# A change to a kernel

A Trainium2 kernel in raw Bass. Each change is traced through the code before it is run; then its result is given, and at the end why.

## The inputs

From the reference program:

~~~python
D_MODEL = 1024
BATCH = 1
SEQ = 256
DEPTH = 1
HEAD_DIM = 64
NSA_HEADS = D_MODEL // (2 * HEAD_DIM)
NSA_KV_GROUPS = max(1, NSA_HEADS // 4)
NSA_HPG = NSA_HEADS // NSA_KV_GROUPS
NSA_CMP_LEN = 32
NSA_CMP_STRIDE = 16
NSA_CMP_HID = 128
NSA_SEL_BLOCK = 64
NSA_SEL_TOP = 16
NSA_WINDOW = 512
NSA_Q_CHUNK = 64
MOBA_HEADS = D_MODEL // (2 * HEAD_DIM)
MOBA_BLOCK = 256
MOBA_TOP = 3
MOBA_Q_CHUNK = 32
N_EXPERTS = 32
TOP_K = 4
D_FF = 1024
SWIGLU_LIMIT = 7.0
SWIGLU_ALPHA = 1.702
MOE_BLOCK = 128
EPS = 1e-6
NEG = -1e30
FORCE_SCORE = 1e4
NSA_W = NSA_HEADS * HEAD_DIM
NSA_KV_W = NSA_KV_GROUPS * HEAD_DIM
MOBA_W = MOBA_HEADS * HEAD_DIM
MIX_W = NSA_W + MOBA_W
IN_WIDTHS = (NSA_W, NSA_KV_W, NSA_KV_W, NSA_KV_W, NSA_KV_W, NSA_KV_W, NSA_KV_W,
             3 * NSA_HEADS, MOBA_W, MOBA_W, MOBA_W)
IN_W = sum(IN_WIDTHS)
_gather_blocks = jax.vmap(jax.vmap(lambda blocks, idx: blocks[idx]))
DEPTH_2 = 2
N_META = 16
N_MIXERS = 2
SB_HEADS = 16
Q_BLOCK = 128
LRU_BLOCKS = 8
def setup_inputs(seed=0):
    out = dict(first_inputs(seed))
    for name, value in second_inputs(seed + 1).items():
        if name != "x":
            out[name + "_2"] = value
    return out
def setup_inputs(seed=0):
    import zlib
    import numpy as np
    out = dict(_drawn_inputs(seed))
    spreads = {}
    factors = {'ada_b': 2.932,
     'ln1_g': 8.0,
     'ln2_g': 4.435,
     'nsa_q_gain': 8.0,
     'nsa_k_gain': 8.0,
     'nsa_cmp_pos': 3.545,
     'moba_q_gain': 8.0,
     'moba_k_gain': 8.0,
     'router_b': 3.46,
     'exp_b1': 8.0,
     'exp_b2': 42.502,
     'norm_mix_2': 3.074,
     'lru_conv_b_2': 49.584,
     'lru_b_rg_2': 200.0,
     'lru_b_ig_2': 163.539,
     'norm_final_2': 23.533,
     'norm_mlp_2': 6.531}
    for name, (base, spread) in spreads.items():
        noise = np.random.default_rng([zlib.crc32(name.encode()), seed]).standard_normal(out[name].shape)
        drawn = base * np.exp(spread * noise) if base else spread * noise
        out[name] = jnp.asarray(drawn.astype(out[name].dtype))
    for name, factor in factors.items():
        out[name] = (out[name] * factor).astype(out[name].dtype)
    return out
~~~

## The kernel

This version passes the check below. Parts that the changes do not touch are left out, as marked.

~~~python
from contextlib import ExitStack
import numpy as np
import concourse.bass as bass
from concourse import mybir
F32 = mybir.dt.float32
BF16 = mybir.dt.bfloat16
I32 = mybir.dt.int32
ALU = mybir.AluOpType
ACT = mybir.ActivationFunctionType
AX = mybir.AxisListType
ds = bass.ds
P = 128
D = 1024
C = D // P
T = 256
META = 16
TT = META + T
DH = 64
EXPERTS = 32
# ... lines 20 to 28 left out
RING = 4
SLOT = 4096
ARENA = 32544
# ... lines 32 to 34 left out
HEAD_NORMS = {0: (0, 8, 0), 1: (Z_KS, 2, 8), 2: (Z_KW, 2, 10), 3: (Z_QM, 8, 12), 4: (Z_KM, 8, 20)}
HEAD_STATS = 28
A_LOADS = ([("mod", 0, 0), ("mod", 0, 1), ("in", 0, 0), ("mod", 0, 2), ("mod", 0, 3)]
           + [("in", 0, c) for c in range(1, 6)] + [("cmp", 0, 0)]
           + [("ada", group, k) for group in (1, 2) for k in range(4)] + [("wout", 0, h) for h in range(2)])
A_CMP, A_N = A_LOADS.index(("cmp", 0, 0)), len(A_LOADS)
MOD_BANK, MOD_TURN_BANK = (6, 7, 7), (5, 7, 7)
B_LOADS = ([("qkv", 0, c) for c in range(6)] + [("wo", 0, c) for c in range(2)]
# ... lines 43 to 45 left out
B_QKV, B_WO, B_UP0, B_DOWN0, B_LIN, B_GATES, B_LIN3, B_LOUT, B_UP1, B_DOWN1 = 0, 6, 8, 16, 24, 27, 28, 29, 31, 39
# ... lines 47 to 49 left out
PIECE = 512
MAX_PASSES = EXPERTS + T * TOP_K // CAP - 1
PC_C, PC_ADAB, PC_LN1, PC_LN2, PC_CONVW = 0, 8, 56, 64, 72
PC_CONVB, PC_BRG, PC_BIG, PC_LAM, PC_NMIX, PC_NMLP, PC_NFIN, PC_GAIN, PC_POS = 128, 136, 144, 152, 160, 176, 192, 200, 204
PARAM_ROWS = (104, 108)
PARAMS = ([("ada_b", 8, 48), ("ln1_g", 56, 8), ("ln2_g", 64, 8), ("lru_conv_w_2", 72, 32)],
          [("lru_conv_b_2", 0, 8), ("lru_b_rg_2", 8, 8), ("lru_b_ig_2", 16, 8), ("lru_lambda_2", 24, 8),
           ("norm_mix_2", 32, 16), ("norm_mlp_2", 48, 16), ("norm_final_2", 64, 8),
           ("nsa_cmp_pos", 76, 32)])
GAINS = ("nsa_q_gain", "nsa_k_gain", "moba_q_gain", "moba_k_gain")
M_SH1, M_SC1, M_G1, M_SH2, M_SC2, M_G2 = 0, 8, 16, 24, 32, 40
N_QKV, N_WO, N_UP0, N_DOWN0, N_LIN, N_GIN, N_GATE, N_LOUT, N_UP1, N_DOWN1 = 0, 24, 32, 64, 72, 80, 81, 104, 112, 144
# ... lines 62 to 65 left out
def slot_amounts(loads, first, amount):
    amount, out = list(amount), []
# ... lines 68 to 72 left out
A_AT, A_AMOUNT = slot_amounts(A_LOADS, 0, [0] * RING)
B_AT, _ = slot_amounts(B_LOADS, A_N, [n + 16 * EXPERTS for n in A_AMOUNT])
def a_freed(n):
    kind, layer, c = A_LOADS[n]
    if (kind, c) == ("in", 0):
        return "in_first", 1
    return {"mod": ("mod_parts", c + 1), "ada": ("mod_parts", 4 * layer + c + 1), "in": ("z_done", 2 * (c + 1)),
# ... lines 80 to 91 stand in the diff
        return "chunk_done", N_GIN1 - 1 + 4 * (c - 1)
    first = {"qkv": N_QKV, "wo": N_WO, "lin": N_LIN, "lout": N_LOUT, "up": (N_UP0, N_UP1)[layer]}[kind]
    return "chunk_done", first + 4 * (c + 1)
# ... lines 95 to 101 left out
    def link(self, ins):
        ins.then_inc(self.sem, 1)
        self.n += 1
        self.eng.wait_ge(self.sem, self.base + self.n)
class Area:
    def __init__(self, arena, at=0):
        self.arena, self.at = arena, at
    def take(self, *shape, dt=F32):
        size = int(np.prod(shape))
        words = size if dt in (F32, I32) else (size + 1) // 2
        part = self.arena[:, self.at:self.at + words]
        self.at += words
        assert self.at <= ARENA, self.at
        if dt != F32:
            part = part.bitcast(dt)
        names = "abcd"[:len(shape)]
        if len(shape) > 1:
            part = part.rearrange(f"p ({' '.join(names)}) -> p {' '.join(names)}",
                                  **{n: s for n, s in zip(names[1:], shape[1:])})
        return part
class Memory:
    def __init__(self, nc, ctx):
        def sb(name, shape, dt=F32):
            return ctx.enter_context(nc.sbuf_tensor(name, shape, dt))
        self.ring = sb("ring", [P, RING, SLOT])
        self.xT = sb("xT", [P, C, TT])
        self.hn = sb("hn", [P, C, TT])
        self.sq = sb("sq", [P, C, TT])
        self.rstd = sb("rstd", [P, TT])
        self.root = sb("root", [P, TT])
        self.prm = sb("prm", [P, 256])
        self.modT = sb("modT", [P, 48])
        self.ident = sb("ident", [P, P])
        self.ones = sb("ones", [P, P])
        self.eps = sb("eps", [P, 1])
# ... lines 137 to 142 left out
        self.ps = ctx.enter_context(nc.psum_tensor("ps", [P, 8, 512], F32))
        arena = sb("arena", [P, ARENA])
# ... lines 145 to 158 left out
        self.bias = a.take(4, SCORES)
# ... lines 160 to 174 left out
        self.hid = a.take(P)
        self.hid2 = a.take(P)
        self.hidT = a.take(P)
        self.cw2 = a.take(2, DH)
        self.kcn = a.take(2, DH)
        self.kcz = a.take(2, 16)
        self.cstat = a.take(8)
        self.cs = a.take(16, 16)
        self.ce = a.take(16, 16)
        self.cmx = a.take(4, 16)
        self.fac = a.take(3, 8)
        self.sums = a.take(3, 4)
# ... lines 187 to 202 left out
        def spare(tile):
            return tile[:].rearrange("p c t -> p (c t)")
# ... lines 205 to 228 left out
        self.column = a.take(2)
# ... lines 230 to 234 left out
        self.index = a.take(EXPERTS)
# ... lines 236 to 255 left out
        self.sp = a.take(2, 2, 432)
# ... lines 257 to 259 left out
        self.bmask = a.take(432, dt=BF16)
# ... lines 261 to 267 stand in the diff
        self.rec = a.take(C, TT + 4)
# ... lines 269 to 272 left out
        self.am = a.take(C, TT)
# ... lines 274 to 282 stand in the diff
prm_turned prm_ready sig_ready cond_ready x_turned x_placed squared norm_summed root_ready
# ... lines 284 to 291 stand in the diff
logits_done top_ready gate_exp picked weights_ready ranks_done w_turned w_placed h2_turned h2_placed
# ... lines 293 to 296 left out
b_root b_rstd b_squared b_summed_up b_h_ready b_relu
# ... lines 298 to 305 stand in the diff
        self.sem = {name: ctx.enter_context(nc.semaphore(name)) for name in SEMAPHORES}
        self.loaded = [ctx.enter_context(nc.semaphore(f"loaded{s}")) for s in range(RING)]
# ... lines 308 to 312 left out
def program_sync(nc, sp, m, s, a):
    def slot(n):
# ... lines 315 to 349 left out
        for q, (rows, words, width, src) in enumerate(source(*load_of)):
# ... lines 351 to 354 left out
        name, value = signal
# ... lines 356 to 367 left out
    for n, load_of in enumerate(A_LOADS):
# ... lines 369 to 395 left out
        last = sp.value_load(m.lasts[0:1, expert - 1:expert], min_val=0, max_val=MAX_PASSES - 1)
# ... lines 397 to 422 left out
        last = sp.value_load(m.lasts[0:1, ds(expert - 1, 1)], min_val=0, max_val=MAX_PASSES - 1)
# ... lines 424 to 434 left out
    with sp.Fori(begin, EXPERTS) as expert:
        load_expert(expert)
    sp.wait_ge(s["w1_parts"], passes * 4)
    for n, load_of in enumerate(B_LOADS):
# ... lines 439 to 444 stand in the diff
    link = chain.link
    link(g.memset(m.ident[:], 0.0))
    link(g.affine_select(out=m.ident[:], in_=m.ident[:], pattern=[[-1, P]], compare_op=ALU.not_equal,
                         fill=1.0, base=0, channel_multiplier=1))
    link(g.memset(m.ones[:], 1.0))
    link(g.memset(m.eps[:], EPS))
# ... lines 451 to 456 left out
    link(g.affine_select(out=m.dist[:, 0:P], in_=m.dist[:, 0:P], pattern=[[-1, P]], compare_op=ALU.is_ge,
                         fill=FAR, base=0, channel_multiplier=1))
    link(g.affine_select(out=m.dist[:, P:384], in_=m.dist[:, P:384], pattern=[[-1, 2 * P]],
                         compare_op=ALU.is_ge, fill=FAR, base=P, channel_multiplier=1))
    link(g.iota(m.cdist, pattern=[[P, 2], [-16, 16]], base=-15, channel_multiplier=1,
                allow_small_or_imprecise_dtypes=True))
    link(g.tensor_scalar(m.cdist, m.cdist, -0.5, None, ALU.add))
    link(g.affine_select(out=m.cdist, in_=m.cdist, pattern=[[P, 2], [-16, 16]], compare_op=ALU.is_ge,
                         fill=FAR, base=-31, channel_multiplier=1))
    link(g.memset(m.cmask, 1.0))
    link(g.affine_select(out=m.cmask, in_=m.cmask, pattern=[[P, 2], [0, 8], [-16, 16]],
                         compare_op=ALU.is_ge, fill=0.0, base=-31, channel_multiplier=1))
# ... lines 469 to 487 left out
    for half in range(2):
# ... lines 489 to 510 left out
        for at, n, f in ((0, 256, 0), (256, P, 2)):
# ... lines 512 to 518 left out
    link(g.affine_select(out=m.upper, in_=m.upper, pattern=[[1, P]], compare_op=ALU.is_gt, fill=0.0,
                         base=0, channel_multiplier=-1))
    link(g.iota(m.slots.rearrange("p (d n) -> p d n", d=2), pattern=[[0, 2], [1, CAP]], base=1,
                channel_multiplier=0, allow_small_or_imprecise_dtypes=True))
    link(g.iota(m.index, pattern=[[1, EXPERTS]], base=0, channel_multiplier=0,
                allow_small_or_imprecise_dtypes=True))
    link(g.iota(m.rowno, pattern=[[0, 1]], base=0, channel_multiplier=1,
                allow_small_or_imprecise_dtypes=True))
# ... lines 527 to 530 left out
        link(g.affine_select(out=part, in_=part, pattern=[[-1, EXPERTS]], compare_op=ALU.is_equal,
                             fill=0.0, base=0, channel_multiplier=1))
# ... lines 533 to 541 left out
        last = pool.value_load(m.lasts[0:1, expert - 1:expert], min_val=0, max_val=MAX_PASSES - 1)
        name, value = pass_freed(last, 0)
# ... lines 544 to 549 left out
        for at in range(0, words, PIECE):
# ... lines 551 to 556 left out
    link(g.affine_select(out=m.lower, in_=m.lower, pattern=[[-1, P]], compare_op=ALU.is_ge, fill=0.0,
                         base=0, channel_multiplier=1))
    link(g.memset(m.mones, -1.0))
    link(g.memset(m.identb, 0.0))
    link(g.affine_select(out=m.identb, in_=m.identb, pattern=[[-1, P]], compare_op=ALU.not_equal,
                         fill=1.0, base=0, channel_multiplier=1))
    link(g.memset(m.bmask, 0.0))
    for at, n in ((0, TT), (TT, TT - P), (2 * TT - P, META)):
        part = m.bmask[:, at:at + n]
        link(g.affine_select(out=part, in_=part, pattern=[[1, n]], compare_op=ALU.is_gt, fill=NEG,
                             base=0, channel_multiplier=-1))
    link(g.memset(m.vtok[:, 2, :], 0.0))
    g.memset(m.za[:, 0, 0, 0:1], 0.0).then_inc(s["b_consts"], 1)
    def sum_squares(number, chunks):
        lo = first_token(number)
        for c in range(1, chunks):
            pool.wait_ge(s["b_squared"], C * number + c + 1)
            add = g.tensor_tensor(m.sq[:, 0, lo:TT], m.sq[:, 0, lo:TT], m.sq[:, c, lo:TT], ALU.add)
            if c < chunks - 1:
                link(add)
        add.then_inc(s["b_summed_up"], 1)
# ... lines 578 to 584 stand in the diff
    return (0, u // 2, u % 2) if u < 8 else (1, u - 8, None)
def program_tensor(nc, pe, m, s, a):
    mm, turn = nc.tensor.matmul, nc.tensor.transpose
    ident = m.ident[:]
    bank = m.bank
    def a_slot(n):
        r, amount = A_AT[n]
        pe.wait_ge(s.loaded[r], amount)
        return m.ring[:, r, :]
    def b_slot(n):
        r, amount = B_AT[n]
        pe.wait_ge(s.loaded[r], amount)
        return m.ring[:, r, :].rearrange("p (k n) -> p k n", n=512)
# ... lines 598 to 609 left out
    def sum_squares(signal, base, out, lo, per):
        for c in range(C):
            if c % per == 0:
                pe.wait_ge(s[signal], base + c // per + 1)
            last = mm(out, m.ones[:], m.sq[:, c, lo:TT], start=(c == 0), stop=(c == C - 1))
        last.then_inc(s["norm_summed"], 1)
# ... lines 616 to 713 left out
    for n, at in enumerate((Z_KS, Z_KW)):
# ... lines 715 to 736 left out
                      start=(k == 0), stop=(k == 15))
# ... lines 738 to 746 stand in the diff
                  start=True, stop=True)
# ... lines 748 to 754 stand in the diff
        for i in range(4):
            at = 32 * (4 * t + i)
            last = mm(bank(1)[:, at:at + 32], m.qT[:, 0, i, P * t:P * t + P], m.kcz, start=True, stop=True)
    last.then_inc(s["cmp_scored"], 1)
# ... lines 759 to 761 left out
    def score(u):
        q, i, _ = unit_of(u)
        b = 2 * (u % 2)
        keys, rows = keys_of(u), (slice(0, 64), slice(64, 128))
        for at, n, q0 in ((0, 256, P), (256, P, 0)):
# ... lines 767 to 770 left out
    def flip(u):
        q, i, branch = unit_of(u)
        pr = probs_of(m, u)
        for h in range(2):
            t1, t0 = pr[:, 384 * h:384 * h + 256], pr[:, 384 * h + 256:384 * h + 384]
# ... lines 776 to 800 left out
    def shift_terms():
# ... lines 802 to 805 left out
        mm(bank(1)[:, 0:EXPERTS], m.ones[:], m.sh_in, start=False, stop=True).then_inc(s["sh_made"], 1)
        pe.wait_ge(s["diag_ready"], 1)
        for h in range(2):
            last = mm(bank(3)[64 * h:64 * h + 64, :], m.ones[:, 0:64], m.diag[:, 4 * h:4 * h + 4, :], start=True,
# ... lines 810 to 812 left out
    pe.wait_ge(s["turned_dve"], 4)
# ... lines 814 to 820 stand in the diff
        if u == 0:
            modulation_half(1, 4)
            modulation_half(1, 5)
        elif u < 3:
            modulation_half(1, 5 + u)
        elif u == 3:
# ... lines 827 to 836 left out
        if 2 <= u < UNITS + 2:
# ... lines 838 to 844 stand in the diff
            q, i, branch = unit_of(w_u)
# ... lines 846 to 874 left out
        for _ in range(count):
            mm(bank(1)[:, 0:T], ident, m.xT[:, 0, META:TT], start=True, stop=True)
    def token_sums(c, first):
        for t in range(2):
            last = mm(bank(1 + t)[:, 0:1], m.sq[:, c, META + P * t:META + P * t + P], m.ones[:, 0:1], start=first,
                      stop=not first)
        return last
# ... lines 882 to 889 left out
        last = logit_parts(c)
# ... lines 891 to 896 left out
        last = mm(bank(3)[:, EXPERTS * t:EXPERTS * t + EXPERTS], m.part[:, P * t:P * t + P], m.eye4, start=True,
                  stop=True)
# ... lines 899 to 995 left out
        for half in range(2):
# ... lines 997 to 1015 left out
    def dense(n0, load, act, lo=0, waits=None, made=None):
# ... lines 1017 to 1027 left out
        lo = first_token(number)
# ... lines 1029 to 1056 left out
        for k0, keys, at in ((0, P, 0), (P, P, TT), (2 * P, META, 416)):
# ... lines 1058 to 1072 left out
        for part, (q0, at) in enumerate(((0, 0), (P, TT), (2 * P, 416))):
# ... lines 1074 to 1094 left out
    def mlp(layer, n_up, n_down, l_up, l_down, norm_number, relu_before):
        lo = first_token(norm_number)
# ... lines 1097 to 1102 stand in the diff
                w = b_slot(l_down + 4 * half + group)
                for q in range(4):
                    for k in range(C):
                        f = C * group + k
                        if half == 0 and q == 0:
                            pe.wait_ge(s["mlp_ready"], 32 * layer + f + 1)
                        last = mm(bank(4 * half + q)[:, lo:TT], w[:, k, P * q:P * q + P], m.mlp[:, f, lo:TT],
                                  start=(f == 0), stop=(f == 31))
                    if group == 3:
# ... lines 1112 to 1126 stand in the diff
              waits=projection_waits(2, c, "chunk_dve", 40))
    def gate_input(n):
        w = b_slot(B_LIN + 2 if n < 4 else B_LIN3)
        q = n % 4
        if n == 0:
            pe.wait_ge(s["chunk_dve"], 40 + 1)
        else:
            pe.wait_ge(s["r_ready"], C + n)
# ... lines 1135 to 1138 left out
    r, amount = B_AT[B_GATES]
# ... lines 1140 to 1154 left out
    for kh in range(2):
        for q in range(4):
            for k in range(4 * kh, 4 * kh + 4):
                if q == 0:
                    pe.wait_ge(s["lru_y"], k + 1)
                last = mm(bank((N_LOUT + q) % 8)[:, META:TT], w[:, k, P * q:P * q + P], m.hs[:, k, META:TT],
                          start=(k == 0), stop=(k == C - 1))
            if kh == 1:
# ... lines 1163 to 1178 stand in the diff
    bank = m.bank
    def copy(dst, src, name, scale=1.0):
        f(dst, src, ACT.Copy, scale=scale).then_inc(s[name], 1)
# ... lines 1182 to 1192 left out
    for v in range(12):
# ... lines 1194 to 1201 left out
        if t == 1 and c in HEAD_NORMS:
            _, heads, s0 = HEAD_NORMS[c]
            act.wait_ge(s["heads_ssq"], c + 1)
            f(m.hroot[:, :, s0:s0 + heads], m.ss[:, :, s0:s0 + heads], ACT.Sqrt, bias=m.eps[:],
              scale=1.0 / DH).then_inc(s["heads_root"], 1)
    act.wait_ge(s["z_copied"], 6)
    f(m.gates, m.z[:, :, Z_G:Z_G + 24], ACT.Sigmoid).then_inc(s["gates_ready"], 1)
    def queries(n, b, q, i0, gain):
        act.wait_ge(s["turned"], n + 1)
        f(m.qT[:, q, i0:i0 + 2, :], bank(b).rearrange("p (i t) -> p i t", i=2), ACT.Copy,
          scale=gain).then_inc(s["turned_act"], 1)
# ... lines 1213 to 1215 left out
    f(m.kA, bank(2).rearrange("p (b t) -> p b t", b=2), ACT.Copy,
      scale=m.prm[:, PC_GAIN + 1:PC_GAIN + 2]).then_inc(s["turned_act"], 1)
    queries(4, 0, 1, 0, m.gain8[:, 2:3])
    queries(6, 2, 1, 2, m.gain8[:, 2:3])
# ... lines 1220 to 1232 stand in the diff
            if branch != 0:
                o = i if q == 0 else 4 + i
                act.wait_ge(s["o_parts"], u - 3)
                copy(m.OT[:, o, :], bank(6)[:, 0:T], "o_copied")
        if u < UNITS:
# ... lines 1238 to 1241 left out
            for q, (at, n) in enumerate(((0, 256), (384, 256), (256, P), (640, P))):
                last = f(pr[:, at:at + n], sc[:, at:at + n], ACT.Exp, bias=m.nmax[:, u % 3, q:q + 1], scale=-1.0,
                         accum_out=m.sums[:, u % 3, q:q + 1])
            last.then_inc(s["exped"], 1)
        if 2 <= u < UNITS + 2:
            n = u - 2
            width = 512 if unit_of(n)[2] == 0 else 384
# ... lines 1249 to 1273 left out
        f(m.sg, m.g, ACT.Sigmoid, scale=1.702).then_inc(s["sg_ready"], 1)
# ... lines 1275 to 1286 left out
    def squares(number, signal, base):
        lo = first_token(number)
        for c in range(C):
            act.wait_ge(s[signal], base + c + 1)
            f(m.sq[:, c, lo:TT], m.xT[:, c, lo:TT], ACT.Square).then_inc(s["b_squared"], 1)
    def root(number):
        lo = first_token(number)
# ... lines 1294 to 1318 left out
    root(1)
    def relu_squares(layer):
        lo = first_token(1 + 2 * layer)
        for n in range(32):
            act.wait_ge(s["b_relu"], 32 * layer + n + 1)
            f(m.mlp[:, n, lo:TT], m.relu[:, n % 8, lo:TT], ACT.Square).then_inc(s["mlp_ready"], 1)
# ... lines 1325 to 1334 stand in the diff
            f((m.r, m.ig)[g][:, n, :], bank((N_GATE + n) % 8)[:, 0:TT], ACT.Sigmoid,
# ... lines 1336 to 1344 stand in the diff
        half = slice(4 * h, 4 * h + 4)
        act.wait_ge(s["mult_in"], h + 1)
        f(m.th[:, half, :], m.th[:, half, :], ACT.Sqrt, scale=-1.0).then_inc(s["mult_root"], 1)
    def gate_square(chunks, count):
        act.wait_ge(s["chunk_dve"], 48 + count)
        f(m.g3[:, chunks, META:TT], m.gx[:, chunks, META:TT], ACT.Square).then_inc(s["gate_squared"], 1)
    def gate_tanh(chunks, count):
        act.wait_ge(s["gate_tanh_in"], count)
        f(m.g3[:, chunks, META:TT], m.g3[:, chunks, META:TT], ACT.Tanh,
          scale=GELU_A * GELU_B).then_inc(s["gate_tanh"], 1)
# ... lines 1355 to 1358 left out
    gate_tanh(4, 2)
    gate_square(6, 7)
    gate_tanh(5, 3)
    gate_square(7, 8)
    gate_tanh(6, 4)
    gate_tanh(7, 5)
# ... lines 1365 to 1377 stand in the diff
    chain = Chain(dve, s["dve_chain"])
    link = chain.link
    def col(at, n=1):
        return m.prm[:, at:at + n]
    dve.wait_ge(s["ident_ready"], 1)
    v.tensor_reduce(m.eye4, m.ident[:].rearrange("p (r e) -> p e r", r=4), AX.X, ALU.add)
# ... lines 1384 to 1393 left out
    def modulation(group):
# ... lines 1395 to 1397 left out
        bias = col(PC_ADAB + 16 * group, 16).rearrange("p (r q) -> p r q", r=4)
# ... lines 1399 to 1402 left out
        cols = slice(256 * h, 256 * h + 256)
# ... lines 1404 to 1407 left out
        bias = col(PC_ADAB, 16).rearrange("p (n h r q) -> p h n r q", n=2, h=2, r=2)[:, h]
        v.tensor_tensor(dst, src, bias, ALU.add).then_inc(s["mod_ready"], 1)
        dve.wait_ge(s["mod_ready"], h + 1)
        half = slice(4 * h, 4 * h + 4)
# ... lines 1412 to 1417 left out
        half = slice(4 * h, 4 * h + 4)
# ... lines 1419 to 1435 left out
    for c, (at, heads, s0) in HEAD_NORMS.items():
# ... lines 1437 to 1471 left out
    dve.wait_ge(s["cmp_hidden"], 1)
# ... lines 1473 to 1494 stand in the diff
        last = v.tensor_scalar(m.kcz[rows, h, 0:15], bank(2)[rows, 256 + 32 * h:256 + 32 * h + 15],
                               m.prm[rows, PC_GAIN + 1:PC_GAIN + 2], None, ALU.mult)
    last.then_inc(s["cmp_kT"], 1)
    dve.wait_ge(s["cmp_scored"], 1)
    link(v.tensor_tensor(m.cs, bank(1)[:, 0:256].rearrange("p (a n) -> p a n", a=16),
# ... lines 1500 to 1507 stand in the diff
    gate = m.gates.rearrange("p t (h i j) -> p t i h j", h=2, i=4)
    link(v.tensor_tensor(m.cmx[:, 3, :].rearrange("p (t i h) -> p t i h", t=2, i=4),
                         m.cmx[:, 2, :].rearrange("p (t i h) -> p t i h", t=2, i=4), gate[:, :, :, :, 0], ALU.mult))
    link(v.tensor_tensor(m.ce, m.ce, m.cmask.rearrange("p a h n -> p (a h) n"), ALU.mult))
# ... lines 1512 to 1518 stand in the diff
        elif u == 4:
            modulation(1)
        elif u == 5:
# ... lines 1522 to 1524 left out
            v.tensor_reduce(m.sh_in, m.rw_sh.rearrange("p c e -> p e c"), AX.X, ALU.add).then_inc(
# ... lines 1526 to 1532 left out
        if u < UNITS:
            _, i, _ = unit_of(u)
# ... lines 1535 to 1538 left out
            sc, bias = m.scores[:, u % 2, :], m.bias[:, i, :]
            for q, (h, at, n) in enumerate(((0, 0, 256), (1, 0, 256), (0, 256, P), (1, 256, P))):
                cols = slice(384 * h + at, 384 * h + at + n)
# ... lines 1542 to 1591 left out
        last = v.scalar_tensor_tensor(m.padded[:, t, 0:EXPERTS], bank(3)[:, EXPERTS * t:EXPERTS * t + EXPERTS],
                                      m.rstd[:, t:t + 1], m.sh_logit, ALU.mult, ALU.add)
# ... lines 1594 to 1710 left out
    def token_scale(number):
        dve.wait_ge(s["b_root"], number + 1)
        lo = first_token(number)
        v.reciprocal(m.rstd[:, lo:TT], m.root[:, lo:TT]).then_inc(s["b_rstd"], 1)
        dve.wait_ge(s["b_rstd"], number + 1)
# ... lines 1716 to 1765 left out
    def mlp(layer, number, n_up, n_down, done, gain):
        lo = first_token(number)
        token_scale(number)
        for n in range(32):
            dve.wait_ge(s["chunk_done"], n_up + n + 1)
            if 32 * layer + n >= 8:
                dve.wait_ge(s["mlp_ready"], 32 * layer + n - 7)
            v.scalar_tensor_tensor(m.relu[:, n % 8, lo:TT], bank(n % 8)[:, lo:TT], 0.0, m.rstd[:, lo:TT], ALU.max,
                                   ALU.mult).then_inc(s["b_relu"], 1)
        residual(n_down, done, gain, lo)
# ... lines 1776 to 1784 stand in the diff
    def gate_input(n):
        dve.wait_ge(s["chunk_done"], (N_GIN if n == 0 else N_GIN1 - 1 + n) + 1)
        v.tensor_tensor(m.gx[:, n, META:TT], bank(n)[:, META:TT], m.rstd[:, META:TT], ALU.mult).then_inc(
            s["chunk_dve"], 1)
    for c in range(C):
        dve.wait_ge(s["chunk_done"], N_LIN + c + 1)
        v.tensor_tensor(m.rec[:, c, 3:3 + TT], bank(c)[:, 0:TT], m.rstd[:], ALU.mult).then_inc(s["chunk_dve"], 1)
        dve.wait_ge(s["chunk_dve"], 40 + c + 1)
# ... lines 1793 to 1799 left out
        last.then_inc(s["u_ready"], 1)
    gate_input(0)
    for c in range(C):
        dve.wait_ge(s["r_ready"], c + 1)
        v.tensor_scalar(m.la[:, c, :], m.r[:, c, :], m.lamc[:, 3, c:c + 1], None, ALU.mult).then_inc(s["a_in"], 1)
    first, second = slice(0, 4), slice(4, 8)
    def entered(h, half):
# ... lines 1807 to 1813 stand in the diff
        dve.wait_ge(s["mult_root"], h + 1)
# ... lines 1815 to 1817 left out
    def cubed(chunks, count):
        x, x3 = m.gx[:, chunks, META:TT], m.g3[:, chunks, META:TT]
        dve.wait_ge(s["gate_squared"], count)
        v.scalar_tensor_tensor(x3, x3, 1.0 / GELU_A, x, ALU.add, ALU.mult).then_inc(s["gate_tanh_in"], 1)
    def gelu(chunks, count):
# ... lines 1823 to 1855 left out
    cubed(7, 5)
    for c in range(5, C):
# ... lines 1858 to 1870 stand in the diff
          "exp_w1", "exp_b1", "exp_w2", "exp_b2", "meta_tokens_2", "norm_mix_2", "norm_mlp_2",
          "sb_w_qkv_2", "sb_w_o_2", "lru_w_in_2", "lru_conv_w_2", "lru_conv_b_2", "lru_w_rg_2",
          "lru_b_rg_2", "lru_w_ig_2", "lru_b_ig_2", "lru_lambda_2", "lru_w_out_2", "mlp_w_up_2",
          "mlp_w_down_2", "norm_final_2"]
def build(nc, a, out):
    with ExitStack() as ctx:
# ... lines 1877 to 1880 left out
        def _(sp):
# ... lines 1882 to 1889 left out
        def _(pool):
# ... lines 1891 to 1914 left out
~~~

## The check

Each version is built for the chip and then run in the instruction-level simulator with its race detector on. The run must end, and the outputs must be finite and agree with the reference within bounds. A version can fail by a data race, a semaphore race, a deadlock, NaN or inf, wrong values, a read of memory that it has not written, or a refusal by the build. The simulator fills memory that was never written with NaN and refuses most reads of bytes that still belong to an earlier tile.

## Change 1, to the kernel above

~~~diff
--- before.py
+++ after.py
@@ -80,12 +80,18 @@
             "cmp": ("cmp_hidden", 1), "wout": ("wout_done", 4 * (c + 1))}[kind]
 def pass_freed(p, part):
     return ("w1_parts", p * 4 + (part + 1)) if part < 4 else ("w2_parts", p * 2 + (part - 3))
+DOWN_PRODUCTS = ((("tokens", 0, 0), ("weights", 0, 0)), (("sum", 1), ("sum", 1)), (("sum", 2), ("sum", 2)),
+                 (("sum", 0), ("sum", 0)), (("tokens", 0, 1), ("weights", 1, 0)), (("tokens", 1, 1), ("sum", 3)),
+                 (("sum", 3), ("weights", 1, 1)))
+FREED = (2, 2, 4, 8, 9, 10, 11)
 def b_freed(n):
     kind, layer, c = B_LOADS[n]
     if kind == "down" and c % 4 < 3:
         return "down_parts", 6 * layer + 3 * (c // 4) + c % 4 + 1
+    if kind == "down" and layer == 1:
+        return "final_done", 7 * (c // 4 + 1)
     if kind == "down":
-        return "chunk_done", (N_DOWN0, N_DOWN1)[layer] + 4 * (c // 4 + 1)
+        return "chunk_done", N_DOWN0 + 4 * (c // 4 + 1)
     if kind == "gates":
         return "chunk_done", N_GATE + 16
     if kind == "lin" and c >= 2:
@@ -261,7 +267,20 @@
         self.identb = a.take(P, dt=BF16)
         a = Area(arena)
         self.mlp = a.take(32, TT)
+        relu_at = a.at
         self.relu = a.take(8, TT)
+        self.out_tok = Area(arena, relu_at).take(2, D)
+        self.asum = a.take(4, 16, P)
+        self.wsum = a.take(2, 4, 4, 256)
+        self.ytok = a.take(2, D)
+        self.fgain = a.take(D)
+        self.part1 = a.take(256)
+        self.part2 = a.take(256)
+        self.part3 = a.take(256)
+        self.junk = a.take(512)
+        self.yss = a.take(2, 3)
+        self.ysum = a.take(2)
+        assert a.at <= ARENA
         a = Area(arena)
         self.gx = a.take(C, TT)
         self.g3 = a.take(C, TT)
@@ -274,9 +293,10 @@
         self.th = a.take(C, TT)
         self.hs = a.take(C, TT)
         self.lamc = a.take(4, C)
-        self.out_tok = Area(arena).take(2, D)
     def bank(self, b):
         return self.ps[:, b, :]
+CMP_DVE = ("tanh_in", "gelu", "hidT", "kroot_in", "k_ready", "exp_in", "probs")
+CMP_ACT = ("tanh", "kroot", "exp")
 SEMAPHORES = """
 c_loaded x_loaded p0_loaded p1_loaded router_loaded bias_loaded
 ident_ready consts_ready pool_chain dve_chain act_chain dve_chain2
@@ -284,8 +304,8 @@
 mod_parts mod_rows mod_turned mod_ready h_ready
 z_done in_first z_copied doubled heads_ssq heads_root heads_normed gates_ready
 turned turned_act turned_dve
-cmp_hidden cmp_tanh_in cmp_tanh cmp_gelu cmp_hidT_done cmp_hidT cmp_kv_done cmp_kroot_in cmp_kroot
-cmp_k_ready cmp_kT_done cmp_kT cmp_scored cmp_exp_in cmp_exp cmp_probs
+cmp_hidden cmp_dve cmp_act cmp_hidT_done cmp_kv_done
+cmp_kT_done cmp_kT cmp_scored
 scored  maxed exped factored scaled flipped flipped_dve flipped_act o_parts o_copied
 diag_ready sh_in_ready sh_made sh_read
 wout_done x1_ready x1_squared x1_summed parts_done part_ready
@@ -298,8 +318,8 @@
 chunk_done down_parts chunk_dve v_turned v_placed b_consts
 b_scored b_clamped b_exp b_ln b_sp b_summed b_w b_o_done b_o_copied
 mlp_ready
-gate_squared gate_tanh_in gate_tanh u_ready r_ready lam_in lam_out a_in a_exp mult_in mult_root lru_y
-final_turned out_ready_dve out_ready_act out_stored
+gate_squared gate_tanh_in gate_tanh u_ready r_ready a_in a_exp mult_in mult_root lru_y
+a_summed w_summed final_done final_dve final_act x_tok_turned x_tok_placed y_scaled out_ready_dve out_ready_act out_stored
 """.split()
 class Signals:
     def __init__(self, nc, ctx):
@@ -439,6 +459,8 @@
         if n >= RING:
             wait_for(b_freed(n - RING))
         load(B_AT[n][0], load_of, s.loaded[B_AT[n][0]])
+        if load_of == ("up", 1, 0):
+            sp.dma_start(m.fgain, a["norm_final_2"].unsqueeze(0).to_broadcast([P, D])).then_inc(s["p1_loaded"], 16)
 def program_gpsimd(nc, pool, m, s, a):
     g = nc.gpsimd
     chain = Chain(pool, s["pool_chain"])
@@ -578,7 +600,11 @@
     for number in range(3):
         sum_squares(number, C)
     sum_squares(3, C)
-    sum_squares(4, C - 1)
+    pool.wait_ge(s["p1_loaded"], 16 * (len(PARAMS[1]) + 2 * len(GAINS) + 2))
+    for t, at, width, done in ((1, 0, 512, 10), (0, 0, 512, 11), (0, 512, 256, 11 + 9), (1, 512, 512, 11 + 10)):
+        pool.wait_ge(s["final_dve"], done)
+        cols = slice(at, at + width)
+        g.tensor_tensor(m.out_tok[:, t, cols], m.ytok[:, t, cols], m.fgain[:, cols], ALU.mult).then_inc(s["y_scaled"], 1)
 def probs_of(m, u):
     return m.probs0 if u % 3 == 0 else m.probs12[:, u % 3 - 1, :]
 def unit_of(u):
@@ -738,9 +764,9 @@
     last.then_inc(s["cmp_hidden"], 1)
     modulation_half(1, 0)
     modulation_half(1, 1)
-    pe.wait_ge(s["cmp_gelu"], 1)
+    pe.wait_ge(s["cmp_dve"], CMP_DVE.index("gelu") + 1)
     turn(bank(1)[:, 128:256], m.hid[:], ident).then_inc(s["cmp_hidT_done"], 1)
-    pe.wait_ge(s["cmp_hidT"], 1)
+    pe.wait_ge(s["cmp_dve"], CMP_DVE.index("hidT") + 1)
     pe.wait_ge(s["router_loaded"], 48)
     for v in range(2):
         last = mm(bank(2)[0:64, 64 * v:64 * v + 64], m.hidT[:, 64 * v:64 * v + 64], m.cw2[:, v, :],
@@ -748,7 +774,7 @@
     last.then_inc(s["cmp_kv_done"], 1)
     modulation_half(1, 2)
     modulation_half(1, 3)
-    pe.wait_ge(s["cmp_k_ready"], 1)
+    pe.wait_ge(s["cmp_dve"], CMP_DVE.index("k_ready") + 1)
     turn(bank(2)[:, 256:320], m.kcn[0:64, :, :], ident[0:64, 0:64]).then_inc(s["cmp_kT_done"], 1)
     pe.wait_ge(s["cmp_kT"], 1)
     for t in range(2):
@@ -814,7 +840,7 @@
     for u in range(UNITS + 3):
         if u < UNITS:
             if u == 0:
-                pe.wait_ge(s["cmp_exp_in"], 1)
+                pe.wait_ge(s["cmp_dve"], CMP_DVE.index("exp_in") + 1)
             if u >= 2:
                 pe.wait_ge(s["maxed"], u - 1)
             score(u)
@@ -838,7 +864,7 @@
             f = u - 2
             pe.wait_ge(s["scaled"], 2 * (f + 1))
             if f == 0:
-                pe.wait_ge(s["cmp_probs"], 1)
+                pe.wait_ge(s["cmp_dve"], CMP_DVE.index("probs") + 1)
             flip(f)
         if u >= 3:
             w_u = u - 3
@@ -1097,6 +1123,9 @@
         for c in range(8):
             dense(n_up + 4 * c, l_up + c, m.hn, lo=lo, made=("b_h_ready", C * norm_number) if c == 0 else None,
                   waits=projection_waits(norm_number, c, "b_relu", relu_before))
+        if layer == 1:
+            last_down()
+            return
         pe.wait_ge(s["b_relu"], relu_before + 32)
         for half in range(2):
             for group in range(4):
@@ -1112,15 +1141,51 @@
                         last.then_inc(s["chunk_done"], 1)
                 if group < 3:
                     last.then_inc(s["down_parts"], 1)
-                if layer == 1 and half == 1 and group == 1:
-                    for c in range(4):
-                        turn_final(c)
-    def turn_final(c):
-        pe.wait_ge(s["b_h_ready"], 4 * C + max(c + 1, 4))
-        for t in range(2):
-            last = turn(bank(2 * t + c // 4)[:, P * (c % 4):P * (c % 4) + P],
-                        m.hn[:, c, META + P * t:META + P * t + P], ident)
-        last.then_inc(s["final_turned"], 1)
+    def turn_residual(t, h):
+        pe.wait_ge(s["chunk_dve"], 64)
+        n = 2 * h + t
+        if n:
+            pe.wait_ge(s["x_tok_placed"], n)
+        else:
+            pe.wait_ge(s["b_relu"], 64)
+        for q in range(4):
+            last = turn(bank(7)[:, P * q:P * q + P], m.xT[:, 4 * h + q, META + P * t:META + P * t + P], ident)
+        last.then_inc(s["x_tok_turned"], 1)
+    def tokens_of(operand, group, k):
+        if operand[0] == "sum":
+            return m.asum[:, operand[1], 4 * group + k, :]
+        _, t, f = operand
+        return m.mlp[:, 8 * group + 4 * f + k, META + P * t:META + P * t + P]
+    def weights_of(operand, w, sums, k):
+        if operand[0] == "sum":
+            return sums[:, operand[1], k, :]
+        _, f, h = operand
+        return w[:, 4 * f + k, 256 * h:256 * h + 256]
+    def last_down():
+        for half in range(2):
+            for group in range(4):
+                n = 4 * half + group
+                w = b_slot(B_DOWN1 + n)
+                for b, (tokens, weights) in enumerate(DOWN_PRODUCTS):
+                    if group == 0 and half == 0:
+                        pe.wait_ge(s["b_relu"], 32 + 24 + b + 1)
+                    elif group == 0:
+                        pe.wait_ge(s["final_dve"], FREED[b])
+                    if b == 0 and half == 0:
+                        pe.wait_ge(s["mlp_ready"], 32 + 8 * group + 8)
+                    if b == 1:
+                        pe.wait_ge(s["a_summed"], group + 1)
+                        pe.wait_ge(s["w_summed"], n + 1)
+                    for k in range(4):
+                        last = mm(bank(b)[:, 0:256], tokens_of(tokens, group, k),
+                                  weights_of(weights, w, m.wsum[:, n % 2], k), start=(group == 0 and k == 0),
+                                  stop=(group == 3 and k == 3))
+                    if group == 3:
+                        last.then_inc(s["final_done"], 1)
+                    elif b == 6:
+                        last.then_inc(s["down_parts"], 1)
+                if half == 0:
+                    turn_residual(group % 2, group // 2)
     mlp(0, N_UP0, N_DOWN0, B_UP0, B_DOWN0, 1, 0)
     for c in range(2):
         dense(N_LIN + 4 * c, B_LIN + c, m.hn, made=("b_h_ready", 2 * C) if c == 0 else None,
@@ -1163,16 +1228,6 @@
                 last.then_inc(s["chunk_done"], 1)
     dense(N_LOUT + 4, B_LOUT + 1, m.hs, lo=META)
     mlp(1, N_UP1, N_DOWN1, B_UP1, B_DOWN1, 3, 32)
-    for c in range(4, C):
-        turn_final(c)
-    pe.wait_ge(s["b_summed_up"], 5)
-    for t in range(2):
-        mm(bank(4 + t)[:, 0:1], m.sq[:, 0, META + P * t:META + P * t + P], m.ones[:, 0:1], start=True, stop=False)
-    pe.wait_ge(s["b_squared"], 5 * C)
-    for t in range(2):
-        last = mm(bank(4 + t)[:, 0:1], m.sq[:, C - 1, META + P * t:META + P * t + P], m.ones[:, 0:1], start=False,
-                  stop=True)
-    last.then_inc(s["norm_summed"], 1)
 GELU_A, GELU_B = 0.044715, 0.7978845608028654
 def program_scalar(nc, act, m, s, a):
     f = nc.scalar.activation
@@ -1220,13 +1275,13 @@
     act.wait_ge(s["turned"], 9)
     f(m.kM[:, 2:4, :], bank(0).rearrange("p (i t) -> p i t", i=2), ACT.Copy,
       scale=m.prm[:, PC_GAIN + 3:PC_GAIN + 4]).then_inc(s["turned_act"], 1)
-    act.wait_ge(s["cmp_tanh_in"], 1)
-    f(m.hid2, m.hid2, ACT.Tanh, scale=GELU_B).then_inc(s["cmp_tanh"], 1)
-    act.wait_ge(s["cmp_kroot_in"], 1)
+    act.wait_ge(s["cmp_dve"], CMP_DVE.index("tanh_in") + 1)
+    f(m.hid2, m.hid2, ACT.Tanh, scale=GELU_B).then_inc(s["cmp_act"], 1)
+    act.wait_ge(s["cmp_dve"], CMP_DVE.index("kroot_in") + 1)
     f(m.cstat[0:64, 1:2], m.cstat[0:64, 0:1], ACT.Sqrt, bias=m.eps[0:64, :],
-      scale=1.0 / DH).then_inc(s["cmp_kroot"], 1)
-    act.wait_ge(s["cmp_exp_in"], 1)
-    f(m.ce, m.cs, ACT.Exp).then_inc(s["cmp_exp"], 1)
+      scale=1.0 / DH).then_inc(s["cmp_act"], 1)
+    act.wait_ge(s["cmp_dve"], CMP_DVE.index("exp_in") + 1)
+    f(m.ce, m.cs, ACT.Exp).then_inc(s["cmp_act"], 1)
     for u in range(UNITS + 4):
         if u >= 4:
             q, i, branch = unit_of(u - 4)
@@ -1325,10 +1380,10 @@
     relu_squares(0)
     squares(2, "chunk_dve", 32)
     root(2)
-    act.wait_ge(s["lam_in"], 1)
+    act.wait_ge(s["a_in"], 1)
     f(m.lamc[:, 0, :], m.lamc[:, 0, :], ACT.Exp, scale=-1.0).then_inc(s["act_chain"], 1)
     act.wait_ge(s["act_chain"], 1)
-    f(m.lamc[:, 0, :], m.lamc[:, 0, :], ACT.Ln, bias=m.ones[:, 0:1]).then_inc(s["lam_out"], 1)
+    f(m.lamc[:, 0, :], m.lamc[:, 0, :], ACT.Ln, bias=m.ones[:, 0:1]).then_inc(s["a_exp"], 1)
     for g in range(2):
         for n in range(C):
             act.wait_ge(s["chunk_done"], N_GATE + 8 * g + n + 1)
@@ -1336,9 +1391,9 @@
               bias=m.prm[:, (PC_BRG, PC_BIG)[g] + n:(PC_BRG, PC_BIG)[g] + n + 1]).then_inc(s["r_ready"], 1)
     for h in range(2):
         half = slice(4 * h, 4 * h + 4)
-        act.wait_ge(s["a_in"], 4 * h + 4)
+        act.wait_ge(s["a_in"], 1 + 4 * h + 4)
         f(m.am[:, half, :], m.la[:, half, :], ACT.Exp).then_inc(s["a_exp"], 1)
-        act.wait_ge(s["a_exp"], 3 * h + 1)
+        act.wait_ge(s["a_exp"], 1 + 3 * h + 1)
         f(m.r[:, half, :], m.am[:, half, :], ACT.Square).then_inc(s["a_exp"], 1)
         f(m.th[:, half, :], m.la[:, half, :], ACT.Tanh).then_inc(s["a_exp"], 1)
     for h in range(2):
@@ -1365,13 +1420,37 @@
     squares(3, "chunk_dve", 56)
     root(3)
     relu_squares(1)
-    squares(4, "chunk_dve", 64)
+    nc.scalar.preload_act_table(ACT.Sqrt)
+    def place_residual(n):
+        act.wait_ge(s["x_tok_turned"], n + 1)
+        t, h = n % 2, n // 2
+        copy(m.ytok[:, t, 512 * h:512 * h + 512], bank(7), "x_tok_placed")
+    def first_product(half):
+        act.wait_ge(s["final_done"], 7 * half + 1)
+        if half == 1:
+            act.wait_ge(s["final_dve"], 2)
+        copy(m.part1, bank(0)[:, 0:256], "final_act")
+    def square_sum(t, lo, width, column, done):
+        act.wait_ge(s["final_dve"], done)
+        f(m.junk[:, 0:width], m.ytok[:, t, lo:lo + width], ACT.Square,
+          accum_out=m.yss[:, t, column:column + 1]).then_inc(s["b_squared"], 1)
+    for n in range(4):
+        if n == 3:
+            first_product(0)
+        place_residual(n)
+    square_sum(1, 0, 512, 0, 10)
+    square_sum(0, 0, 512, 0, 11)
+    first_product(1)
+    square_sum(1, 768, 256, 2, 11 + 7)
+    square_sum(0, 512, 256, 1, 11 + 9)
+    square_sum(1, 512, 256, 1, 11 + 10)
+    square_sum(0, 768, 256, 2, 11 + 11)
     act.wait_ge(s["norm_summed"], 7)
-    f(m.root[:, 0:2], m.ps[:, 4:6, 0], ACT.Sqrt, bias=m.eps[:], scale=1.0 / D).then_inc(s["b_root"], 1)
+    f(m.root[:, 0:2], m.ysum, ACT.Sqrt, bias=m.eps[:], scale=1.0 / D).then_inc(s["b_root"], 1)
     act.wait_ge(s["b_rstd"], 5)
+    act.wait_ge(s["y_scaled"], 4)
     for t in range(2):
-        act.wait_ge(s["final_turned"], C)
-        copy(m.out_tok[:, t, 512:D], bank(2 * t + 1), "out_ready_act", scale=m.rstd[:, t:t + 1])
+        copy(m.out_tok[:, t, 512:D], m.out_tok[:, t, 512:D], "out_ready_act", scale=m.rstd[:, t:t + 1])
 def program_vector(nc, dve, m, s, a):
     v = nc.vector
     bank = m.bank
@@ -1473,22 +1552,22 @@
     link(v.tensor_copy(m.hid, bank(1)[:, 0:P]))
     link(v.tensor_tensor(m.hid2, m.hid, m.hid, ALU.mult))
     link(v.tensor_scalar(m.hid2, m.hid2, GELU_A, 1.0, ALU.mult, ALU.add))
-    v.tensor_tensor(m.hid2, m.hid2, m.hid, ALU.mult).then_inc(s["cmp_tanh_in"], 1)
-    dve.wait_ge(s["cmp_tanh"], 1)
+    v.tensor_tensor(m.hid2, m.hid2, m.hid, ALU.mult).then_inc(s["cmp_dve"], 1)
+    dve.wait_ge(s["cmp_act"], CMP_ACT.index("tanh") + 1)
     link(v.scalar_tensor_tensor(m.hid2, m.hid2, 1.0, m.hid, ALU.add, ALU.mult))
-    v.tensor_scalar(m.hid, m.hid2, 0.5, None, ALU.mult).then_inc(s["cmp_gelu"], 1)
+    v.tensor_scalar(m.hid, m.hid2, 0.5, None, ALU.mult).then_inc(s["cmp_dve"], 1)
     dve.wait_ge(s["cmp_hidT_done"], 1)
-    v.tensor_copy(m.hidT, bank(1)[:, P:2 * P]).then_inc(s["cmp_hidT"], 1)
+    v.tensor_copy(m.hidT, bank(1)[:, P:2 * P]).then_inc(s["cmp_dve"], 1)
     dve.wait_ge(s["cmp_kv_done"], 1)
     link(v.tensor_copy(m.vcz[0:15, 0, :], bank(2)[0:15, 64:128]))
     link(v.tensor_copy(m.vcz[32:47, 1, :], bank(2)[32:47, 64:128]))
     link(v.tensor_copy(m.kcn[0:64, 0, :], bank(2)[0:64, 0:64]))
     link(v.tensor_tensor(m.hid2[0:64, 0:64], m.kcn[0:64, 0, :], m.kcn[0:64, 0, :], ALU.mult))
-    v.tensor_reduce(m.cstat[0:64, 0:1], m.hid2[0:64, 0:64], AX.X, ALU.add).then_inc(s["cmp_kroot_in"], 1)
-    dve.wait_ge(s["cmp_kroot"], 1)
+    v.tensor_reduce(m.cstat[0:64, 0:1], m.hid2[0:64, 0:64], AX.X, ALU.add).then_inc(s["cmp_dve"], 1)
+    dve.wait_ge(s["cmp_act"], CMP_ACT.index("kroot") + 1)
     link(v.reciprocal(m.cstat[0:64, 2:3], m.cstat[0:64, 1:2]))
     link(v.tensor_scalar(m.kcn[0:64, 1, :], m.kcn[0:64, 0, :], m.cstat[0:64, 2:3], None, ALU.mult))
-    v.tensor_copy(m.kcn[0:64, 0, :], m.kcn[0:64, 1, :]).then_inc(s["cmp_k_ready"], 1)
+    v.tensor_copy(m.kcn[0:64, 0, :], m.kcn[0:64, 1, :]).then_inc(s["cmp_dve"], 1)
     dve.wait_ge(s["cmp_kT_done"], 1)
     for h in range(2):
         rows = slice(64 * h, 64 * h + 64)
@@ -1500,8 +1579,8 @@
                          m.cbias.rearrange("p a h n -> p (a h) n"), ALU.add))
     link(v.tensor_reduce(m.cmx[:, 0, :], m.cs, AX.X, ALU.max))
     v.tensor_tensor(m.cs, m.cs, m.cmx[:, 0, :].unsqueeze(2).to_broadcast([P, 16, 16]),
-                    ALU.subtract).then_inc(s["cmp_exp_in"], 1)
-    dve.wait_ge(s["cmp_exp"], 1)
+                    ALU.subtract).then_inc(s["cmp_dve"], 1)
+    dve.wait_ge(s["cmp_act"], CMP_ACT.index("exp") + 1)
     link(v.tensor_reduce(m.cmx[:, 1, :], m.ce, AX.X, ALU.add))
     link(v.reciprocal(m.cmx[:, 2, :], m.cmx[:, 1, :]))
     dve.wait_ge(s["gates_ready"], 1)
@@ -1512,7 +1591,7 @@
     v.tensor_tensor(m.cpz.rearrange("p a (x n) -> p a x n", n=32)[:, :, 0:2, 0:15],
                     m.ce.rearrange("p (a h) n -> p a h n", h=2)[:, :, :, 0:15],
                     m.cmx[:, 3, :].rearrange("p (a h) -> p a h", h=2).unsqueeze(3).to_broadcast([P, 8, 2, 15]),
-                    ALU.mult).then_inc(s["cmp_probs"], 1)
+                    ALU.mult).then_inc(s["cmp_dve"], 1)
     for u in range(UNITS + 2):
         if u == 3:
             modulation_rows(1)
@@ -1776,9 +1855,9 @@
     mlp(0, 1, N_UP0, N_DOWN0, 32, PC_NMIX + C)
     lam = col(PC_LAM, C)
     link(v.tensor_scalar(m.lamc[:, 1, :], lam, -1.0, 0.0, ALU.mult, ALU.max))
-    v.scalar_tensor_tensor(m.lamc[:, 0, :], lam, -1.0, lam, ALU.mult, ALU.max).then_inc(s["lam_in"], 1)
+    v.scalar_tensor_tensor(m.lamc[:, 0, :], lam, -1.0, lam, ALU.mult, ALU.max).then_inc(s["a_in"], 1)
     link(v.memset(m.rec[:, :, 0:3], 0.0))
-    dve.wait_ge(s["lam_out"], 1)
+    dve.wait_ge(s["a_exp"], 1)
     link(v.tensor_tensor(m.lamc[:, 2, :], m.lamc[:, 0, :], m.lamc[:, 1, :], ALU.add))
     link(v.tensor_scalar(m.lamc[:, 3, :], m.lamc[:, 2, :], -8.0, None, ALU.mult))
     token_scale(2)
@@ -1807,7 +1886,7 @@
         dve.wait_ge(s["r_ready"], 12 + 4 * h)
         link(v.tensor_tensor(m.ig[:, half, :], m.ig[:, half, :], m.u[:, half, :], ALU.mult))
     def complement(h, half):
-        dve.wait_ge(s["a_exp"], 3 * h + 3)
+        dve.wait_ge(s["a_exp"], 1 + 3 * h + 3)
         v.scalar_tensor_tensor(m.th[:, half, :], m.r[:, half, :], 1.0, m.th[:, half, :], ALU.add,
                                ALU.mult).then_inc(s["mult_in"], 1)
     def weighted(h, half):
@@ -1858,13 +1937,97 @@
         gelu(c, c - 2)
         gated(c, 1)
     residual(N_LOUT, 56, PC_NMLP + C, META)
-    mlp(1, 3, N_UP1, N_DOWN1, 64, PC_NFIN)
+    def token_sums(group, n):
+        if n == 0:
+            dve.wait_ge(s["mlp_ready"], 32 + 8 * group + 8)
+        quarter = [[m.mlp[:, 8 * group + 4 * f:8 * group + 4 * f + 4, META + P * t:META + P * t + P] for f in range(2)]
+                   for t in range(2)]
+        s1, s2, s3, s4 = (m.asum[:, i, 4 * group:4 * group + 4, :] for i in range(4))
+        if n == 0:
+            link(v.tensor_tensor(s1, quarter[1][0], quarter[1][1], ALU.add))
+        elif n == 1:
+            link(v.tensor_tensor(s2, s1, quarter[0][0], ALU.subtract))
+        elif n == 2:
+            link(v.tensor_tensor(s3, quarter[0][0], quarter[1][0], ALU.subtract))
+        else:
+            v.tensor_tensor(s4, quarter[0][1], s2, ALU.subtract).then_inc(s["a_summed"], 1)
+    def weight_sums(slot, n):
+        if n == 0:
+            r, amount = B_AT[B_DOWN1 + slot]
+            dve.wait_ge(s.loaded[r], amount)
+            if slot >= 2:
+                done, value = b_freed(B_DOWN1 + slot - 2)
+                dve.wait_ge(s[done], value)
+        w = m.ring[:, B_AT[B_DOWN1 + slot][0], :].rearrange("p (f k h n) -> p f k h n", f=2, k=4, h=2)
+        t1, t2, t3, t4 = (m.wsum[:, slot % 2, i] for i in range(4))
+        if n == 0:
+            link(v.tensor_tensor(t1, w[:, 0, :, 1], w[:, 0, :, 0], ALU.subtract))
+        elif n == 1:
+            link(v.tensor_tensor(t2, w[:, 1, :, 1], t1, ALU.subtract))
+        elif n == 2:
+            link(v.tensor_tensor(t3, w[:, 1, :, 1], w[:, 0, :, 1], ALU.subtract))
+        else:
+            v.tensor_tensor(t4, t2, w[:, 1, :, 0], ALU.subtract).then_inc(s["w_summed"], 1)
+    def outputs(half):
+        y = [[m.ytok[:, t, 512 * half + 256 * n:512 * half + 256 * n + 256] for n in range(2)] for t in range(2)]
+        p1, p6, p7, p5, p2, p4, p3 = (bank(b)[:, 0:256] for b in range(7))
+        def put(out, a, b, after, op=ALU.add):
+            if after:
+                dve.wait_ge(s["final_dve"], 11 * half + after)
+            v.tensor_tensor(out, a, b, op).then_inc(s["final_dve"], 1)
+        def product(b):
+            dve.wait_ge(s["final_done"], 7 * half + b + 1)
+        dve.wait_ge(s["x_tok_placed"], 2 * half + 2)
+        product(0)
+        put(y[0][0], p1, y[0][0], 0)
+        product(1)
+        dve.wait_ge(s["final_act"], half + 1)
+        put(m.part2, p6, m.part1, 0)
+        put(y[0][1], m.part2, y[0][1], 2)
+        product(2)
+        put(m.part3, p7, m.part2, 0)
+        put(y[1][0], m.part3, y[1][0], 4)
+        put(y[1][1], m.part3, y[1][1], 0)
+        product(3)
+        put(y[1][1], p5, y[1][1], 6)
+        put(y[0][1], p5, y[0][1], 0)
+        product(4)
+        put(y[0][0], p2, y[0][0], 0)
+        product(5)
+        put(y[1][0], y[1][0], p4, 0, ALU.subtract)
+        product(6)
+        put(y[0][1], p3, y[0][1], 8)
+    token_scale(3)
+    for n in range(32):
+        dve.wait_ge(s["chunk_done"], N_UP1 + n + 1)
+        dve.wait_ge(s["mlp_ready"], 32 + n - 7)
+        v.scalar_tensor_tensor(m.relu[:, n % 8, META:TT], bank(n % 8)[:, META:TT], 0.0, m.rstd[:, META:TT], ALU.max,
+                               ALU.mult).then_inc(s["b_relu"], 1)
+        if n > 9 and 2 <= n % 8 < 6:
+            token_sums(n // 8 - 1, n % 8 - 2)
+    for n in range(4):
+        weight_sums(0, n)
+    for n in range(4):
+        weight_sums(1, n)
+    for n in range(4):
+        token_sums(3, n)
+    for slot in range(2, 8):
+        for n in range(4):
+            weight_sums(slot, n)
+        if slot == 4:
+            outputs(0)
+    outputs(1)
+    dve.wait_ge(s["p1_loaded"], 16 * (len(PARAMS[1]) + 2 * len(GAINS) + 2))
+    dve.wait_ge(s["final_dve"], 22)
+    link(v.tensor_tensor(m.out_tok[:, 0, 768:D], m.ytok[:, 0, 768:D], m.fgain[:, 768:D], ALU.mult))
+    dve.wait_ge(s["b_squared"], 4 * C + 6)
+    v.tensor_reduce(m.ysum, m.yss, AX.X, ALU.add).then_inc(s["norm_summed"], 1)
     dve.wait_ge(s["b_root"], 5)
     v.reciprocal(m.rstd[:, 0:2], m.root[:, 0:2]).then_inc(s["b_rstd"], 1)
     dve.wait_ge(s["b_rstd"], 5)
-    dve.wait_ge(s["final_turned"], C)
+    dve.wait_ge(s["y_scaled"], 4)
     for t in range(2):
-        v.tensor_scalar(m.out_tok[:, t, 0:512], bank(2 * t), m.rstd[:, t:t + 1], None,
+        v.tensor_scalar(m.out_tok[:, t, 0:512], m.out_tok[:, t, 0:512], m.rstd[:, t:t + 1], None,
                         ALU.mult).then_inc(s["out_ready_dve"], 1)
 INPUTS = ["x", "c", "ada_w", "ada_b", "ln1_g", "ln2_g", "w_in", "nsa_q_gain", "nsa_k_gain", "nsa_cmp_pos",
           "nsa_cmp_w1", "nsa_cmp_w2", "moba_q_gain", "moba_k_gain", "w_out", "router_w", "router_b",
~~~

### Trace

1. Hunks in order.
- New tables `DOWN_PRODUCTS`, `FREED`; `b_freed` of the layer-1 last down group becomes `final_done` 7 or 14.
- Arena: `out_tok` moves onto `relu`; new `asum`, `wsum`, `ytok`, `fgain`, `part1..3`, `junk`, `yss`, `ysum`.
- Semaphores: `cmp_*` merge into `cmp_dve`, `cmp_act`; `lam_in`/`lam_out` merge into `a_in`/`a_exp`; new `final_*`, `x_tok_*`, `a_summed`, `w_summed`, `y_scaled`.
- Sync: `fgain` DMA on `p1_loaded`.
- GpSimd: four gain products into `out_tok`.
- TensorE: renumbered waits; `last_down` (banks 0-6), `turn_residual` (bank 7); `turn_final` and the last norm matmuls removed.
- ScalarE: renumbered waits; `place_residual`, `first_product`, `square_sum`, in-place final scale.
- VectorE: renumbered waits; `token_sums`, `weight_sums`, `outputs`, final norm.

2. Space. In words: mlp 8704, relu 2176, asum 8192, wsum 8192, ytok 2048, fgain 1024, parts 768, junk 512, yss 6, ysum 2 = 31624, or 126496 bytes against 130176. It fits. `out_tok` takes 2048 of relu's 2176.

3. Merged semaphores. `cmp_dve` is incremented only by VectorE, in the order tanh_in, gelu, hidT, kroot_in, k_ready, exp_in, probs, which equals `CMP_DVE`. Each next increment sits behind a wait that depends on the previous one or behind a `link`. `cmp_act` goes tanh, kroot, exp. `a_in`: 1 from lam, then 8, waits 5 and 9. `a_exp`: 1, then 2-4 and 5-7; ScalarE waits 2 and 5, VectorE 4 and 7. The counts agree.

4. `fgain` DMA. It is issued after load 31 `("up", 1, 0)`, behind `b_freed(27)` = `chunk_done` N_GATE+16. Does it land on live LRU buffers? `fgain` is words 29312-30336. The places of `th` and `hs` depend on left-out lines 269-278, so the overlap cannot be formed. The wait is 16·(8+8+2) = 288; the earlier loads on `p1_loaded` are also left out.

5. Algebra. Banks: 0 = A00·B00, 1 = s2·t2, 2 = s3·t3, 3 = s1·t1, 4 = A01·B10, 5 = A11·t4, 6 = s4·B11. These are P1, P6, P7, P5, P2, P4, P3, matching the unpacking. y00 = P1+P2; y01 = P1+P6+P5+P3; y10 = P1+P6+P7−P4; y11 = P1+P6+P7+P5. This is the Winograd scheme with t4 = t2−B10, so the signs hold. Each product has its own bank, `start` at group 0, k 0. Each `put` has at most one PSUM input; GpSimd touches SBUF only.

6. Bank entry, half 0. Bank b waits `b_relu` 57+b, the read of up chunk 24+b from bank b. Bank 7 waits 64, then `x_tok_placed` n. All four turns, n = 0..3, fall in half 0. The ScalarE copy follows `x_tok_turned`. Closed by those waits.

7. Bank reuse, half 1. Numbering the puts 1-11: bank 0 is read by put 1 and by the ScalarE copy, which put 2 waits on through `final_act`, so FREED 2 covers both. Bank 1: put 2; bank 2: put 4; bank 3: puts 7, 8; bank 4: 9; bank 5: 10; bank 6: 11. `FREED` = (2,2,4,8,9,10,11) agrees.

8. Deadlock? VectorE order: weight sums 0, 1, token sums 3, weight sums 2, 3, 4, `outputs(0)`, 5, 6, 7, `outputs(1)`. Slot 4 waits `down_parts` 9; slot 5 waits `final_done` 7; slots 6 and 7 wait 10 and 11. TensorE n=4 needs `w_summed` 5 and `final_dve` up to 11, all issued before slot 5. ScalarE's `first_product(0)` precedes `place_residual(3)`; VectorE needs only `x_tok_placed` 2 in half 0, and TensorE needs 3 at n=3. In the relu loop, n=10 waits `mlp_ready` 40, needing relu n=7, done. `norm_summed` reaches 7 and `b_squared` 38. No cycle.

9. Same-engine order inside `outputs`. The Trainium skill, "VectorE: DVE Perf Modes", says the drain does not make a same-engine read-after-write safe; a semaphore removes the hazard. Put 3 waits 2, put 5 waits 4, put 7 waits 6, put 8 follows the wait on 6 (covers put 3), put 9 likewise (put 1), put 10 likewise (put 5), put 11 waits 8. Half 1 rewrites `part2`, `part3` after linked weight sums. Closed.

10. Bank 0 while `outputs` starts. ScalarE: `act.wait_ge(s["final_done"], 7 * half + 1)` then `copy(m.part1, bank(0)[:, 0:256], "final_act")`. VectorE: `product(0)` waits the same `final_done` 7·half+1, then `put(y[0][0], p1, y[0][0], 0)` reads `bank(0)[:, 0:256]`. The wait on `final_act` stands after put 1, not before it. Is the pair ordered in half 0? VectorE's earlier waits are `x_tok_placed` 2, raised before the copy in ScalarE's order, and `down_parts` 9. None follows the copy. ScalarE in half 0 waits on nothing from `outputs`. In half 1 ScalarE waits `final_dve` 2 and 11, all half-0 puts, while put 12 waits `x_tok_placed` 4 (after the half-0 copy only) and `final_done` 8. So ScalarE and VectorE read bank 0, all four quadrants, with nothing between them, both released by one increment. The Trainium skill, "PSUM — Partial Sum Buffer", states that any two engines on one bank and quadrant at once collide, ScalarE read with VectorE read included, raising an error and returning wrong data. In half 1 VectorE has finished slot 7's sums before `final_done` 8 and both engines start together. This is a PSUM bank conflict.

11. Tail. GpSimd writes `out_tok` over `relu` after `final_dve` 10; TensorE had waited `mlp_ready` 64, so all relu reads ended. Columns: t1 0:512 (puts 7, 10), t0 0:512 (11), t0 512:768 (20), t1 512:1024 (21), VectorE t0 768:1024 (22). All of `out_tok` is written. ScalarE's read of t0 768:1024 is ordered by `b_rstd` 5. All six `yss` columns are written.

12. `junk`. Six ScalarE `square_sum` writes land on `m.junk`; except for the third, whose wait on `final_dve` 18 follows `final_act` 2, their waits on `final_dve` do not follow the previous square. This is a write-after-write pair on a first-in-first-out queue; the Trainium skill does not say whether it needs a semaphore. A lesser suspicion, of the same kind.

13. Weighing. Counts, algebra, space and waits close. The unordered ScalarE and VectorE reads of bank 0 exist on every schedule and are met first at `outputs(0)`, before the `junk` writes; the `fgain` overlap stays undecided and would also be a race. The doubt is whether the detector flags read against read in PSUM. The forecast is a data race by bank conflict on bank 0.

Verdict before the run: it fails with a data race (chance of passing: 42 in 100).

### Result

The version failed with a data race.

~~~text
PsumBankConflict: PSUM bank conflict (core 0): DVE READ(ps) and the earlier Activation READ(ps) both use PSUM bank 0, partitions 0-31, and nothing orders them: the earlier instruction is Activation instruction #456 and engine DVE is only synchronized with Activation instructions through #454.
Prior Instruction I-1801 : ACT Activation wait:S[final_done]>=1 out=[dt.float32@arena_set+30336:[[32544, 128], [1, 256]]] in=[dt.float32@ps_set:[[4096, 128], [1, 256]], 0, 1, 0] func=ActivationFunctionType.Copy  update:S[final_act]++1
Current Instruction I-3190 : DVE TensorTensor wait:S[final_done]>=1 out=[dt.float32@arena_set+27264:[[32544, 128], [1, 256]]] in=[dt.float32@ps_set:[[4096, 128], [1, 256]], dt.float32@arena_set+27264:[[32544, 128], [1, 256]]] op=AluOpType.add  update:S[final_dve]++1
~~~

## Why change 1 failed

Another version passed the same check. Against the failing version:

~~~diff
--- before.py
+++ after.py
@@ -83,7 +83,7 @@
 DOWN_PRODUCTS = ((("tokens", 0, 0), ("weights", 0, 0)), (("sum", 1), ("sum", 1)), (("sum", 2), ("sum", 2)),
                  (("sum", 0), ("sum", 0)), (("tokens", 0, 1), ("weights", 1, 0)), (("tokens", 1, 1), ("sum", 3)),
                  (("sum", 3), ("weights", 1, 1)))
-FREED = (2, 2, 4, 8, 9, 10, 11)
+FREED = (1, 2, 4, 8, 9, 10, 11)
 def b_freed(n):
     kind, layer, c = B_LOADS[n]
     if kind == "down" and c % 4 < 3:
@@ -277,7 +277,7 @@
         self.part1 = a.take(256)
         self.part2 = a.take(256)
         self.part3 = a.take(256)
-        self.junk = a.take(512)
+        self.ysq = spare(self.sq)[:, 0:2 * D].rearrange("p (t n) -> p t n", t=2)
         self.yss = a.take(2, 3)
         self.ysum = a.take(2)
         assert a.at <= ARENA
@@ -1432,7 +1432,7 @@
         copy(m.part1, bank(0)[:, 0:256], "final_act")
     def square_sum(t, lo, width, column, done):
         act.wait_ge(s["final_dve"], done)
-        f(m.junk[:, 0:width], m.ytok[:, t, lo:lo + width], ACT.Square,
+        f(m.ysq[:, t, lo:lo + width], m.ytok[:, t, lo:lo + width], ACT.Square,
           accum_out=m.yss[:, t, column:column + 1]).then_inc(s["b_squared"], 1)
     for n in range(4):
         if n == 3:
@@ -1970,7 +1970,7 @@
             v.tensor_tensor(t4, t2, w[:, 1, :, 0], ALU.subtract).then_inc(s["w_summed"], 1)
     def outputs(half):
         y = [[m.ytok[:, t, 512 * half + 256 * n:512 * half + 256 * n + 256] for n in range(2)] for t in range(2)]
-        p1, p6, p7, p5, p2, p4, p3 = (bank(b)[:, 0:256] for b in range(7))
+        p6, p7, p5, p2, p4, p3 = (bank(b)[:, 0:256] for b in range(1, 7))
         def put(out, a, b, after, op=ALU.add):
             if after:
                 dve.wait_ge(s["final_dve"], 11 * half + after)
@@ -1978,10 +1978,9 @@
         def product(b):
             dve.wait_ge(s["final_done"], 7 * half + b + 1)
         dve.wait_ge(s["x_tok_placed"], 2 * half + 2)
-        product(0)
-        put(y[0][0], p1, y[0][0], 0)
+        dve.wait_ge(s["final_act"], half + 1)
+        put(y[0][0], m.part1, y[0][0], 0)
         product(1)
-        dve.wait_ge(s["final_act"], half + 1)
         put(m.part2, p6, m.part1, 0)
         put(y[0][1], m.part2, y[0][1], 2)
         product(2)
~~~

The message names two reads of PSUM bank 0. ScalarE's I-1801 is `copy(m.part1, bank(0)[:, 0:256], "final_act")` in `first_product(0)`. VectorE's I-3190 is `put(y[0][0], p1, y[0][0], 0)` in `outputs(0)`, where `p1` is `bank(0)[:, 0:256]`. Both wait only for `final_done` >= 1, so one TensorE increment releases both. VectorE's last tie to ScalarE is `x_tok_placed` 2, raised before that copy, and `dve.wait_ge(s["final_act"], half + 1)` comes after the put.

The rule comes from the Trainium skill, "PSUM — Partial Sum Buffer", and the message agrees with it: two engines on one bank and quadrant at once collide, reads against reads included. A chip would be harmed whenever the two reads overlap, since it raises a collision error and colliding reads return wrong data.

The repair removes bank 0 from the unpacking, moves the `final_act` wait ahead of the first put, and reads `m.part1` from SBUF. ScalarE becomes the only reader of bank 0, which cures the fault. `FREED[0]` drops to 1, which holds because put 1 now follows the copy through `final_act`.

The trace's second suspicion, the repeated writes to `m.junk`, is absent from the passing version, whose squares go to disjoint ranges of `m.ysq`. Whether `junk` alone fails the check is not run.

The trace in hindsight. Step 10 decided it: it named both instructions, the shared `final_done` increment and the late `final_act` wait. One statement in step 10 does not hold: "In half 1 VectorE has finished slot 7's sums before `final_done` 8". In `last_down` only the product with `b == 1` waits for `w_summed`, and bank 0's product raises `final_done` 8 before that wait, so no wait in the code puts the sums first; the missing order between the two reads does not depend on it. Step 4 also gives the left-out lines as 269-278, but only 269 to 272 are left out: line 273 is printed, and `th` and `hs` stand in the diff. Steps 4 (`fgain` overlap, count 288) and 8 (`norm_summed` 7, `b_squared` 38) rested on left-out lines. The result settles step 13's doubt: the detector flags read against read in PSUM. The passing version keeps the `fgain` DMA as written, so the check accepts it. The `junk` doubt of step 12 stays open.

To carry over. When a change gives one PSUM bank two readers on different engines, check that one waits on the other's completion, not just both on the matmul's semaphore. Two reads of one bank and quadrant collide too.
